# A change to a kernel

A Trainium2 kernel in Tile. Each change is traced through the code before it is run; then its result is given, and at the end why.

## The inputs

From the reference program:

~~~python
D_MODEL = 2048
BATCH = 1
SEQ = 256
DEPTH = 1
N_HEADS = 16
N_KV_HEADS = 4
HEAD_DIM = 128
ROPE_DIM = HEAD_DIM // 4
ROPE_THETA = 500000.0
IDX_HEADS = 16
IDX_DIM = 64
IDX_ROPE_DIM = IDX_DIM // 4
TOPK_MAX = 256
Q_BLOCK = 128
D_INNER = 2 * D_MODEL
SSM_HEAD_DIM = 64
SSM_HEADS = D_INNER // SSM_HEAD_DIM
SSM_GROUPS = 8
SSM_STATE = 128
CONV_WIDTH = 4
CHUNK = 128
CONV_CH = D_INNER + 2 * SSM_GROUPS * SSM_STATE
D_FF = 5504
LN_EPS = 1e-5
RMS_EPS = 1e-5
DEEPNORM_ALPHA = (2 * DEPTH) ** 0.25
DEEPNORM_BETA = (8 * DEPTH) ** -0.25
IN_WIDTHS = (N_HEADS * HEAD_DIM, N_KV_HEADS * HEAD_DIM, N_KV_HEADS * HEAD_DIM,
             IDX_HEADS * IDX_DIM, IDX_DIM, IDX_HEADS,
             D_INNER, CONV_CH, SSM_HEADS, 2 * D_MODEL)
W_IN_TOTAL = sum(IN_WIDTHS)
kernel_name = "hybrid_dsa_mamba2_macaron_deepnorm"
_first_inputs = setup_inputs
~~~

The reference program's inputs, by name, type and shape:

~~~text
x: float32 [1, 256, 2048]
ln1_g: float32 [1, 2048]
ln1_b: float32 [1, 2048]
ffn1_w_gu: float32 [1, 2048, 11008]
ffn1_w_down: float32 [1, 5504, 2048]
w_in: float32 [1, 2048, 18576]
conv_w: float32 [1, 4, 6144]
conv_b: float32 [1, 6144]
dt_bias: float32 [1, 64]
A_log: float32 [1, 64]
D_skip: float32 [1, 64]
ssm_norm_w: float32 [1, 4096]
w_o_attn: float32 [1, 2048, 2048]
w_o_ssm: float32 [1, 4096, 2048]
w_out: float32 [1, 2048, 2048]
ln2_g: float32 [1, 2048]
ln2_b: float32 [1, 2048]
ffn2_w_gu: float32 [1, 2048, 11008]
ffn2_w_down: float32 [1, 5504, 2048]
ln3_g: float32 [1, 2048]
ln3_b: float32 [1, 2048]
~~~

## The kernel

This version passes the check below. Parts that the changes do not touch are left out, as marked.

~~~python
import math
from contextlib import ExitStack
import numpy as np
import concourse.bass as bass
import concourse.tile as tile
from concourse import mybir
from concourse._compat import with_exitstack
F32 = mybir.dt.float32
FR = mybir.dt.float32r
I32 = mybir.dt.int32
AF = mybir.ActivationFunctionType
ALU = mybir.AluOpType
AX = mybir.AxisListType
P = 128
S = 256
NT = 2
D = 2048
DC = D // P
DFF = 5504
FC = DFF // P
DI = 4096
G = 8
NH = 64
N_HEADS = 16
N_KV = 4
IDX_HEADS = 16
N_TOP = 64
ALPHA = 2.0 ** 0.25
LN_EPS = 1e-5
RMS_EPS = 1e-5
NEG_CAUSAL = -2.0e38
NEG_TAKEN = -3.0e38
MASKED = -1.0e30
CHUNK = 2048
PIECE = 1024
TAIL = 3
HEAD = 4
LAST = 7
Q0, K0, V0, QI0, KI0, WI0 = 0, 2048, 2560, 3072, 4096, 4160
Z0 = 4176
XS0 = Z0 + DI
B0 = XS0 + DI
C0 = B0 + 1024
DT0 = C0 + 1024
GA0 = DT0 + NH
GS0 = GA0 + D
def _r(a, n):
    return np.arange(a, a + n)
def _gu_cols():
    out = []
    for b in range(0, DFF, 256):
        n = min(256, DFF - b)
        out.append(np.concatenate([_r(b, n), _r(DFF + b, n)]))
    return out
def _plain_cols(n, step=512):
    return [_r(b, step) for b in range(0, n, step)]
def _normed_cols():
    return _plain_cols(D)[:-1] + [_r(D - 512, 256), _r(D - 256, 256)]
def _in_cols():
    att = np.concatenate([_r(QI0, 512), _r(KI0, 64), _r(WI0, 16), _r(DT0, 64), _r(QI0 + 512, 512), _r(K0, 512),
                          _r(V0, 512), _r(Q0, 2048)])
    cuts = [0, 512, 912] + [912 + 512 * i for i in range(1, 7)] + [4240]
    blocks = {"att": [att[a:b] for a, b in zip(cuts[:-1], cuts[1:])]}
    blocks["ga"] = [_r(GA0 + c, 512) for c in range(0, D, 512)]
    blocks["gs"] = [_r(GS0 + c, 512) for c in range(0, D, 512)]
    ssd = []
    for g in range(G):
        ssd.append(np.concatenate([_r(B0 + 128 * g, 128), _r(C0 + 128 * g, 128)]))
        ssd.append(_r(XS0 + 512 * g, 512))
        ssd.append(_r(Z0 + 512 * g, 512))
    blocks["ssd"] = ssd
    return blocks
IN_ORDER = ("att", "ga", "ssd", "gs")
def _chunks(nk, n, lead=False):
    pk = PIECE // n
    ck = CHUNK // n // pk * pk
    out, k = [], 0
    while k < nk:
        c = min(ck // 2 if lead and k < ck else ck, nk - k)
        out.append((k, c))
        k += c
    return out
def _offsets(cols, nk):
    offs, at = [], 0
    for c in cols:
        offs.append((at, nk, len(c)))
        at += nk * len(c) * P
    return offs
class Gemm:
    def __init__(self, w, off, nk, n, act, done, name, start=None, lead=False):
        self.w, self.off, self.nk, self.n, self.act, self.done, self.name = w, off, nk, n, act, done, name
        self.start, self.lead = start, lead
@with_exitstack
def hybrid_layer(ctx: ExitStack, tc: tile.TileContext, A, out):
    nc = tc.nc
    consts = ctx.enter_context(tc.tile_pool(name="consts", bufs=1))
    slots = ctx.enter_context(tc.tile_pool(name="slots", bufs=8))
    rawp = ctx.enter_context(tc.tile_pool(name="rawp", bufs=3))
    splitp = ctx.enter_context(tc.tile_pool(name="splitp", bufs=4))
    tmp = ctx.enter_context(tc.tile_pool(name="tmp", bufs=1))
    psg = ctx.enter_context(tc.tile_pool(name="psg", bufs=4, space=bass.MemoryType.PSUM))
    psa = ctx.enter_context(tc.tile_pool(name="psa", bufs=4, space=bass.MemoryType.PSUM))
    dram = ctx.enter_context(tc.tile_pool(name="dram", bufs=1, space=bass.MemoryType.DRAM))
    ctx.enter_context(tc.manual_schedule())
    uid = [0]
    def nm(s):
        uid[0] += 1
        return f"{s}_{uid[0]}"
    def slot(shape, dt=F32, name="slot"):
        return slots.tile(shape, dt, name=nm(name), tag="slot")
    def unit(i, shape=(P, 512), dt=F32):
        return tmp.tile(list(shape), dt, name=nm(f"u{i}"), tag=f"u{i}")
    def aux(shape=(P, 512)):
        return psa.tile(list(shape), F32, name=nm("aux"), tag="aux")
    cst = consts.tile([P, 384], F32, name="cst")
    par = consts.tile([P, 336], F32, name="par")
    rows = consts.tile([P, 192], F32, name="rows")
    ident = cst[:, 0:128]
    tri = cst[:, 128:256]
    negT = cst[:, 256:384]
    lnp = par[:, 0:64].rearrange("p (k c) -> p k c", k=4)
    norm_w = par[:, 64:96]
    conv_w = par[:, 96:288].rearrange("p (c j) -> p c j", j=4)
# ... lines 124 to 127 left out
    def step():
        for ch in (fast, slow):
            while ch:
                try:
                    next(ch[0])
                    break
                except StopIteration:
                    ch.pop(0)
        for g in list(side):
            try:
                next(g)
            except StopIteration:
                side.remove(g)
    def drain(ch):
        while ch:
            for _ in ch[0]:
                pass
            ch.pop(0)
    def load(i, cut=0):
        pc = pieces[i]
        job, ck = pc["job"], pc["chunk"]
        if ck and "raw" not in pc:
            w = ck * job.n
            raw = pc["raw"] = rawp.tile([P, CHUNK], F32, name=nm("raw"), tag="raw")
            for a in range(0, w, cut or w):
                b = min(w, a + (cut or w))
                nc.sync.dma_start(raw[:, a:b], bass.AP(tensor=job.w.tensor,
                                                       offset=job.w.offset + job.off + pc["k0"] * job.n * P + a,
                                                       ap=[[w, P], [1, b - a]]))
    def high(i, cut=0):
# ... lines 158 to 164 left out
        hi = pc["at"][0] if "at" in pc else splitp.tile([P, PIECE], FR, name=nm("hi"), tag="hi")
        pc["hi"] = hi[:, :nk * n].rearrange("p (k n) -> p k n", n=n)
        for b in range(0, nk * n, cut or nk * n):
            c = slice(b, b + (cut or nk * n))
            nc.scalar.copy(hi[:, c], pc["src"][:, c])
    def low_(i, eng=None, cut=0):
        pc = pieces[i]
        n, nk = pc["job"].n, pc["nk"]
        lo = pc["at"][1] if "at" in pc else splitp.tile([P, PIECE], FR, name=nm("lo"), tag="lo")
        pc["lo"] = lo[:, :nk * n].rearrange("p (k n) -> p k n", n=n)
        src = pc["src"].rearrange("p (k n) -> p k n", n=n)
        for k in range(0, nk, cut or nk):
            ks = slice(k, k + (cut or nk))
            (eng or nc.vector).tensor_sub(pc["lo"][:, ks], src[:, ks], pc["hi"][:, ks].bitcast(F32))
    def split_to(ih, il):
        ih, il = min(len(pieces) - 1, ih), min(len(pieces) - 1, il)
        while state["hi"] <= ih or state["lo"] <= il:
            if state["hi"] <= ih:
                high(state["hi"])
                state["hi"] += 1
            if state["lo"] <= il and state["lo"] < state["hi"]:
                low_(state["lo"])
                state["lo"] += 1
    def add_job(job):
        pk = PIECE // job.n
        job.first = len(pieces)
        for c0, cn in _chunks(job.nk, job.n, job.lead):
            for k0 in range(c0, c0 + cn, pk):
                pieces.append(dict(job=job, k0=k0, nk=min(pk, c0 + cn - k0), chunk=cn if k0 == c0 else 0))
        job.count = len(pieces) - job.first
    def begin(j):
        j.ps = [psg.tile([P, 512], F32, name=nm("ps"), tag="ps") for _ in range(NT)]
        if j.start:
            fast.append(j.start())
# ... lines 199 to 211 left out
    def run_pieces(j, a, b):
        for i in range(j.first + a, j.first + b):
            split_to(i + 3, i + 2)
            step()
            mm(i, range(NT))
    def run(jobs_, skip=0):
        for j in jobs_:
            if not skip:
                begin(j)
            run_pieces(j, skip, j.count)
            skip = 0
            j.done(j.ps)
    eps = consts.tile([P, 1], F32, name="eps")
    nc.gpsimd.memset(eps, LN_EPS)
    def root_table():
        d = tmp.tile([P, 1], F32, name=nm("dummy"), tag="dummy")
        nc.scalar.activation(d, eps, AF.Sqrt)
    def ln_gather(stats, t):
        w = tmp.tile([P, 8], F32, name=nm("ve"), tag="ve", bufs=2)
        nc.vector.bn_aggr(w[:, 0:2], stats[:, t])
        nc.scalar.activation(w[:, 5:6], w[:, 1:2], AF.Sqrt, bias=eps)
        return w
    def ln_rest(w):
        mv, var, y, nmr, sd, a = w[:, 0:2], w[:, 2:3], w[:, 3:4], w[:, 4:5], w[:, 5:6], w[:, 6:7]
        nc.vector.tensor_scalar(var, mv[:, 1:2], LN_EPS, None, op0=ALU.add)
        nc.vector.reciprocal(y, sd)
        nc.vector.scalar_tensor_tensor(a, y, var, y, op0=ALU.mult, op1=ALU.mult)
        nc.vector.tensor_scalar(a, a, -0.5, 1.5, op0=ALU.mult, op1=ALU.add)
        nc.vector.tensor_mul(y, y, a)
        nc.vector.scalar_tensor_tensor(nmr, mv[:, 0:1], -1.0, y, op0=ALU.mult, op1=ALU.mult)
        return y, nmr
    def ln_stats(stats, t):
        return ln_rest(ln_gather(stats, t))
    def boundary(jl, jn, fin, which, scratch):
# ... lines 246 to 249 left out
        for i in range(HEAD):
            pieces[n + i]["at"] = [h[:, i] for h in heads]
        y, stats = fin["y"], fin["stats"]
        new, rs = {}, {}
        def norm(t, a, b, eng):
            yc = y[:, t, a * P:b * P]
            if eng is nc.scalar:
                nc.scalar.activation(yc, yc, AF.Identity, bias=rs[t][1], scale=rs[t][0])
            else:
                eng.tensor_scalar(yc, yc, rs[t][0], rs[t][1], op0=ALU.mult, op1=ALU.add)
        def turn(c, t):
            pt = [aux((P, 2, P)) for _ in range(2)]
            for k in range(4):
                nc.tensor.transpose(pt[k // 2][:, k % 2], y[:, t, (4 * c + k) * P:(4 * c + k + 1) * P], ident)
            f = unit(t + 2 * (c % 2), (P, 4, P))
            hi, lo = (v[:, 4 * c:4 * c + 4, t * P:(t + 1) * P] for v in (new["hi"], new["lo"]))
            def affine(k, eng):
                kc = 4 * c + k
                g, b = lnp[:, 2 * which, kc:kc + 1], lnp[:, 2 * which + 1, kc:kc + 1]
                if eng is nc.scalar:
                    nc.scalar.activation(f[:, k], pt[k // 2][:, k % 2], AF.Identity, bias=b, scale=g)
                else:
                    eng.tensor_scalar(f[:, k], pt[k // 2][:, k % 2], g, b, op0=ALU.mult, op1=ALU.add)
            def high_(k):
                nc.scalar.copy(hi[:, k], f[:, k])
            def rest_(k, eng):
                eng.tensor_sub(lo[:, k], f[:, k], hi[:, k].bitcast(F32))
            return affine, high_, rest_
        def turn_all(c, t, eng, low_eng):
            affine, high_, rest_ = turn(c, t)
            for k in range(4):
                affine(k, eng)
            high_(slice(0, 4))
            rest_(slice(0, 4), low_eng)
        for i in range(n - TAIL, n):
            mm(i, [0])
# ... lines 286 to 352 left out
        def rest():
            turn_all(3, 0, nc.vector, nc.gpsimd)
            turn_all(3, 1, nc.vector, nc.gpsimd)
            yield
        fast.append(rest())
        def store():
# ... lines 359 to 369 left out
            for t in range(NT):
                for cb in range(4):
                    cs = slice(cb * 512, (cb + 1) * 512)
                    nc.gpsimd.tensor_mul(y[:, t, cs], y[:, t, cs], gb[:, 0, cs])
                    yield
# ... lines 375 to 379 left out
    def with_norm(j, cb, res, fin):
        c0 = _normed_cols()[cb][0]
        cs = slice(c0, c0 + j.n)
        def load(c):
            w = len(_normed_cols()[c])
            at = _normed_cols()[c][0]
            fin["r", c] = [unit(4 + 2 * (c % 2) + t, (P, w)) for t in range(NT)]
            for t in range(NT):
                nc.scalar.dma_start(fin["r", c][t], res[t * P:(t + 1) * P, at:at + w])
        def start():
            if cb == 0:
                root_table()
                fin["y"] = slot([P, NT, D], F32, "y")
                fin["stats"] = tmp.tile([P, NT, 5, 6], F32, name=nm("stats"), tag="stats")
                load(0)
            if cb < len(_normed_cols()) - 1:
                load(cb + 1)
            yield
        def evac(t):
            yt = fin["y"][:, t, cs]
            nc.vector.scalar_tensor_tensor(yt, fin["r", cb][t], ALPHA, j.ps[t][:, :j.n], op0=ALU.mult, op1=ALU.add)
            nc.vector.bn_stats(fin["stats"][:, t, cb, :], yt)
        def done(ps):
            def work():
                for t in range(NT):
                    evac(t)
                    yield
            fast.append(work())
        j.start, j.evac, j.done = start, evac, done
        return j
    def ffn(wgu, wdn, get_act, res):
        ht = {}
        fin = {}
        def h_tiles(q):
            if q not in ht:
                nk = min(16, FC - 16 * q)
                ht[q] = (slot([P, nk, S], FR, "h_hi"), slot([P, nk, S], FR, "h_lo"))
            return ht[q]
        def gu_done(b, w):
            def f(ps):
                nf = w // P
                def work():
                    hs = [unit(t, (P, 256)) for t in range(NT)]
                    for t in range(NT):
                        nc.scalar.activation(hs[t][:, :w], ps[t][:, :w], AF.Silu)
                    yield
                    for t in range(NT):
                        nc.vector.scalar_tensor_tensor(hs[t][:, :w], hs[t][:, :w], 0.5, ps[t][:, w:2 * w],
                                                       op0=ALU.mult, op1=ALU.mult)
                    yield
                    pt = aux((P, 2, S))
                    for ff in range(nf):
                        for t in range(NT):
                            nc.tensor.transpose(pt[:, ff, t * P:(t + 1) * P], hs[t][:, ff * P:(ff + 1) * P], ident)
                    kc = 2 * b
                    hi, lo = h_tiles(kc // 16)
                    k_ = slice(kc % 16, kc % 16 + nf)
                    nc.scalar.copy(hi[:, k_], pt[:, :nf])
                    yield
                    nc.vector.tensor_sub(lo[:, k_], pt[:, :nf], hi[:, k_].bitcast(F32))
                fast.append(work())
            return f
        def h_act(kc):
            hi, lo = ht[kc // 16]
            return hi[:, kc % 16], lo[:, kc % 16]
# ... lines 445 to 451 left out
    def get_act(kc):
        return act["hi"][:, kc], act["lo"][:, kc]
    mx = {}
    sm = {n: consts.tile(sh, F32, name="sm_" + n) for n, sh in dict(
        wi=[P, NT, IDX_HEADS], dt=[P, NT, NH], a=[P, NT, NH], wx=[P, NH], ea=[P, NH], dh=[P, NH], na=[P, NT, NH]).items()}
    ATT_SEGS = [
# ... lines 458 to 467 left out
    def tables():
        at = slot([P, 320], F32, "tables")
        nc.scalar.dma_start(at, A["cst"][:, 384:704])
        mx["low"] = at[:, 0:128]
        mx["rope_q"] = at[:, 128:256].rearrange("p (t k r) -> p t k r", t=2, k=2)
        mx["rope_i"] = at[:, 256:320].rearrange("p (t k r) -> p t k r", t=2, k=2)
        yield
    def rope(ev, t, off, nh, hd):
        rot = hd // 4
        r = rot // 2
        tab = mx["rope_q" if hd == 128 else "rope_i"]
        u = unit(2, (P, 2, 256))
        xv = ev[:, off:off + nh * hd].rearrange("p (h d) -> p h d", d=hd)
        a = u[:, 0, :nh * rot].rearrange("p (h d) -> p h d", d=rot)
        b = u[:, 1, :nh * rot].rearrange("p (h d) -> p h d", d=rot)
# ... lines 483 to 487 left out
    WIDTH = {"ki": 64, "wi": 16, "dt": 64, "qi": 64, "q": 128, "k": 128, "v": 128}
    def att_done(b):
        segs = ATT_SEGS[b]
        def first():
            mx["qT"] = slot([P, N_HEADS, S], F32, "qT")
            kv = slot([P, 4096], F32, "kv")
            mx["kT"] = kv[:, 0:1024].rearrange("p (h s) -> p h s", s=S)
            mx["V"] = kv[:, 1024:2048].rearrange("p (t d) -> p t d", t=NT)
            mx["qiT"] = kv[:, 2048:4096].rearrange("p (h s) -> p h s", s=S)
            mx["kiT"] = tmp.tile([P, S], F32, name=nm("kiT"), tag="k1")
        def work(ps):
            evs = []
            spans = [(off, off + nh * WIDTH[k]) for k, _, nh, off in segs if k != "v"]
            c0, c1 = min(x[0] for x in spans), max(x[1] for x in spans)
            for t in range(NT):
                ev = unit(t)
                evs.append(ev)
                nc.scalar.copy(ev[:, c0:c1], ps[t][:, c0:c1])
                for k, h0, nh, off in segs:
                    if k == "v":
                        nc.scalar.copy(mx["V"][:, t, h0 * P:(h0 + nh) * P], ps[t][:, off:off + nh * P])
                    elif k == "wi":
                        nc.vector.tensor_copy(sm["wi"][:, t], ps[t][:, off:off + 16])
                    elif k == "dt":
                        nc.vector.tensor_add(sm["dt"][:, t], ps[t][:, off:off + 64], rows[:, 0:64])
                    elif k == "ki":
                        rope(ev, t, off, 1, 64)
                    else:
                        rope(ev, t, off, nh, 64 if k == "qi" else 128)
            if b == 1:
                slow.append(dt_work())
            yield
            yield
            for k, h0, nh, off in segs:
                if k == "ki":
                    u = unit(2, (P, NT, 128))
                    for t in range(NT):
                        nc.vector.tensor_copy(u[:, t].rearrange("p (r d) -> p r d", r=2),
                                              evs[t][:, None, off:off + 64].to_broadcast([P, 2, 64]))
                    yield
                    pt = aux((P, S))
                    for t in range(NT):
                        nc.tensor.transpose(pt[:, t * P:(t + 1) * P], u[:, t], ident)
                    nc.scalar.copy(mx["kiT"], pt)
                    yield
                elif k in ("q", "k", "qi"):
                    dst = mx[k + "T"]
                    h, ncol = (h0 // 2, nh // 2) if k == "qi" else (h0, nh)
                    for c in range(0, ncol, 2):
                        pt = aux((P, 2, S))
                        for i in range(2):
                            for t in range(NT):
                                nc.tensor.transpose(pt[:, i, t * P:(t + 1) * P],
                                                    evs[t][:, off + (c + i) * P:off + (c + i + 1) * P], ident)
                        nc.scalar.copy(dst[:, h + c:h + c + 2], pt)
                        yield
            if b == 2:
                slow.append(indexer())
            if b == 5:
                slow.append(attention())
        def f(ps):
            if b == 0:
                first()
            fast.append(work(ps))
        return f
    def dt_work():
        w = unit(6, (P, 4, 2 * NH))
        x_ = sm["dt"].rearrange("p t h -> p (t h)")
        e, s, s2, acc = (w[:, i] for i in range(4))
# ... lines 557 to 581 left out
        nc.tensor.matmul(pa[:, 2], tri[:, 127:128].to_broadcast([P, P]), dta[:, 0], start=True, stop=True)
        nc.scalar.copy(sm["a"], pa[:, 0:2])
        nc.scalar.mul(sm["na"], pa[:, 0:2], -1.0)
        nc.vector.tensor_sub(sm["wx"], pa[:, 2], sm["a"][:, 0])
# ... lines 586 to 592 left out
        for t in range(NT):
            nc.tensor.transpose(pt[:NH, t], sm["a"][:, t], ident)
        at = unit(6, (P, NT, P))
        nc.scalar.copy(at[:NH], pt[:NH])
        yield
        nc.scalar.dma_start(adr.rearrange("t h l -> h t l"), at[:NH])
    def indexer():
        sc = mx["sc"] = unit(4, (P, NT, S))
        am = mx["am"] = unit(5, (P, NT, S))
        low = mx["low"]
        for t in range(NT):
            nk = (t + 1) * P
            nh = 512 // nk
            for h0 in range(0, IDX_HEADS, 2 * nh):
                lgs = [aux((P, nh, nk)) for _ in range(2)]
                for j in range(nh):
                    for o in range(2):
                        hp = slice(64 * o, 64 * o + 64)
                        nc.tensor.matmul(lgs[o][:, j], mx["qiT"][hp, h0 // 2 + j, t * P:(t + 1) * P],
                                         mx["kiT"][hp, :nk], start=True, stop=True)
                rs = [unit((3, 6)[o], (P, nh, nk)) for o in range(2)]
                for o in range(2):
                    nc.scalar.activation(rs[o], lgs[o], AF.Relu, scale=64 ** -0.5 * IDX_HEADS ** -0.5)
                yield
                for o in range(2):
                    for j in range(nh):
                        h = h0 + 2 * j + o
                        w = sm["wi"][:, t, h:h + 1]
                        if h == 0:
                            nc.vector.tensor_scalar(sc[:, t, :nk], rs[o][:, j], w, None, op0=ALU.mult)
                        else:
                            nc.vector.scalar_tensor_tensor(sc[:, t, :nk], rs[o][:, j], w, sc[:, t, :nk],
                                                           op0=ALU.mult, op1=ALU.add)
                    if o == 0:
                        yield
            dg = slice(t * P, nk)
            row = sc[:, t, :nk]
            fill = unit(6, (P, P))
            nc.vector.tensor_scalar(fill, low, -1.0, -NEG_CAUSAL, op0=ALU.add, op1=ALU.mult)
            nc.vector.tensor_mul(sc[:, t, dg], sc[:, t, dg], low)
            nc.vector.tensor_add(sc[:, t, dg], sc[:, t, dg], fill)
            yield
            for i in range(N_TOP // 8):
                m8 = tmp.tile([P, 8], F32, name=nm("m8"), tag="m8", bufs=2)
# ... lines 637 to 644 left out
    def attention():
        mx["at_hi"] = slot([P, N_HEADS, S], FR, "at_hi")
        mx["at_lo"] = slot([P, N_HEADS, S], FR, "at_lo")
        todo = [(kv, t) for kv in range(N_KV) for t in range(NT)]
        live, n = [], 0
        while todo or live:
            if todo and n % 5 == 0:
                live.append(attend(*todo.pop(0)))
            n += 1
            for u in list(live):
                try:
                    next(u)
                except StopIteration:
                    live.remove(u)
            yield
    def attend(kv, t):
        scale = P ** -0.5
        nk = (t + 1) * P
        nh = 512 // nk
        ts_ = slice(t * P, nk)
        st = tmp.tile([P, 3, 4], F32, name=nm("st"), tag="st", bufs=2)
        pr, sps = [], []
        for j0 in range(0, 4, nh):
            sp = aux((P, nh, nk))
            for j in range(nh):
                nc.tensor.matmul(sp[:, j], mx["qT"][:, 4 * kv + j0 + j, ts_], mx["kT"][:, kv, :nk],
                                 start=True, stop=True)
            sps.append((j0, sp))
        for j0, sp in sps:
            p_ = unit(6 + j0 // 2, (P, nh, nk))
            nc.vector.tensor_add(p_, sp, mx["am"][:, t, None, :nk].to_broadcast([P, nh, nk]))
            nc.vector.tensor_reduce(st[:, 0, j0:j0 + nh], p_, axis=AX.X, op=ALU.max)
            pr += [p_[:, j] for j in range(nh)]
            if j0 + nh < 4:
                yield
        nc.vector.tensor_scalar(st[:, 0], st[:, 0], -scale, None, op0=ALU.mult)
        yield
        for j in range(4):
            nc.scalar.activation(pr[j], pr[j], AF.Exp, bias=st[:, 0, j:j + 1], scale=scale,
                                 accum_out=st[:, 1, j:j + 1])
        yield
        nc.vector.reciprocal(st[:, 2], st[:, 1])
        for j in range(4):
            nc.vector.tensor_scalar(pr[j], pr[j], st[:, 2, j:j + 1], None, op0=ALU.mult)
        yield
        pv, pend = None, []
        for c in range(t + 1):
            pt = aux((P, 4, P))
            for j in range(4):
                nc.tensor.transpose(pt[:, j], pr[j][:, c * P:(c + 1) * P], ident)
            pT = unit(4 - c, (P, 4, P))
            nc.scalar.copy(pT, pt)
            pend.append(pT)
            if c:
                pv = aux((P, 4, P))
                nc.tensor.matmul(pv, mx["V"][:, 0, kv * P:(kv + 1) * P], pend[0], start=True, stop=False)
            yield
        if pv is None:
            pv = aux((P, 4, P))
        nc.tensor.matmul(pv, mx["V"][:, t, kv * P:(kv + 1) * P], pend[t], start=t == 0, stop=True)
        yield
        hi, lo = mx["at_hi"][:, 4 * kv:4 * kv + 4, ts_], mx["at_lo"][:, 4 * kv:4 * kv + 4, ts_]
        nc.scalar.copy(hi, pv)
        yield
        nc.vector.tensor_sub(lo, pv, hi.bitcast(F32))
    def ga_done(cb):
        def work(ps):
            if cb == 0:
                mx["ga"] = slot([P, NT, D], F32, "ga")
            for t in range(NT):
                nc.scalar.activation(mx["ga"][:, t, cb * 512:(cb + 1) * 512], ps[t], AF.Tanh, scale=0.5)
                yield
        return lambda ps: fast.append(work(ps))
    def gs_done(cb):
        def work(ps):
            mx["gs", cb] = [unit((2, 0, 4, 6)[cb] + t) for t in range(NT)]
            for t in range(NT):
                nc.scalar.activation(mx["gs", cb][t], ps[t], AF.Tanh, scale=0.5)
                yield
        return lambda ps: fast.append(work(ps))
    def oa_done(cb):
        def work(ps):
            for t in range(NT):
                m = mx["ga"][:, t, cb * 512:(cb + 1) * 512]
                nc.vector.scalar_tensor_tensor(m, m, 1.0, ps[t], op0=ALU.add, op1=ALU.mult)
                yield
        return lambda ps: fast.append(work(ps))
    def os_done(cb):
        cs = slice(cb * 512, (cb + 1) * 512)
        def work(ps):
            if cb == 0:
                mx["m_hi"] = slot([P, DC, S], FR, "m_hi")
                mx["m_lo"] = slot([P, DC, S], FR, "m_lo")
            for t in range(NT):
                g = mx["gs", cb][t]
                nc.vector.scalar_tensor_tensor(g, g, 1.0, ps[t], op0=ALU.add, op1=ALU.mult)
            yield
            for t in range(NT):
                m = mx["ga"][:, t, cs]
                (nc.gpsimd if t == 0 else nc.vector).tensor_add(m, m, mx["gs", cb][t])
            yield
            low = None
            for c in range(4 * cb, 4 * cb + 4, 2):
                pt = aux((P, 2, S))
                for i in range(2):
                    for t in range(NT):
                        nc.tensor.transpose(pt[:, i, t * P:(t + 1) * P],
                                            mx["ga"][:, t, (c + i) * P:(c + i + 1) * P], ident)
                if low:
                    low()
                hi, lo = mx["m_hi"][:, c:c + 2], mx["m_lo"][:, c:c + 2]
                nc.scalar.mul(hi, pt, 0.5)
                low = lambda lo=lo, pt=pt, hi=hi: nc.vector.scalar_tensor_tensor(
                    lo, pt, 0.5, hi.bitcast(F32), op0=ALU.mult, op1=ALU.subtract)
                yield
            low()
        return lambda ps: fast.append(work(ps))
    zz = {}
    bct = {}
    def conv_steps(evs, c0, cts, dst, a):
        pt = aux((P, 2, S))
        for i in range(2):
            for t in range(NT):
                nc.tensor.transpose(pt[:, i, t * P:(t + 1) * P], evs[t][:, (c0 + i) * P:(c0 + i + 1) * P], ident)
        for i, ct in enumerate(cts):
            nc.scalar.activation(a[:, i], pt[:, i], AF.Identity, bias=conv_b[:, ct:ct + 1],
                                 scale=conv_w[:, ct, 3:4])
        yield
        for n, (j, i) in enumerate(((2, 0), (2, 1), (1, 0), (1, 1), (0, 0), (0, 1))):
            d, ct = 3 - j, cts[i]
            nc.vector.scalar_tensor_tensor(a[:, i, d:], pt[:, i, :S - d], conv_w[:, ct, j:j + 1], a[:, i, d:],
                                           op0=ALU.mult, op1=ALU.add)
            if n == 2:
                yield
        yield
        nc.scalar.activation(dst, a, AF.Tanh, scale=0.5)
        yield
        nc.vector.scalar_tensor_tensor(dst, dst, 1.0, a, op0=ALU.add, op1=ALU.mult)
        yield
    def bc_done(g):
        def work(ps):
            if "ssd" not in mx:
                mx["ssd"] = slot([P, 8, 512], F32, "ssd")
            ev = unit(3, (P, NT, 256))
            for t in range(NT):
                nc.scalar.copy(ev[:, t], ps[t][:, :256])
            bct[g] = mx["ssd"][:, 6 + g % 2].rearrange("p (c s) -> p c s", c=2)
            yield
            yield from conv_steps([ev[:, t] for t in range(NT)], 0, (32 + g, 40 + g), bct[g], unit(2, (P, 2, S)))
        return lambda ps: fast.append(work(ps))
    def x_done(g):
        return lambda ps: side.append(ssd(g, ps))
    def z_done(g):
        def work(ps):
            zz[g] = mx["ssd"][:, 4:6]
            for t in range(NT):
                nc.scalar.activation(zz[g][:, t], ps[t], AF.Tanh, scale=0.5)
            yield
            for t in range(NT):
                nc.vector.scalar_tensor_tensor(zz[g][:, t], zz[g][:, t], 1.0, ps[t], op0=ALU.add, op1=ALU.mult)
                yield
        return lambda ps: fast.append(work(ps))
    def ssd(g, ps):
        half = g // 4
        buf = mx["ssd"]
        xs = buf[:, 0:2].rearrange("p a (c s) -> p (a c) s", s=S)
        dec = buf[:, 2:4].rearrange("p a (h l) -> p (a h) l", l=P)
        hs = slice(8 * g, 8 * g + 8)
        h8 = lambda v: v.rearrange("p (h d) -> p h d", d=64)
        bc8 = lambda v: v[:, :, None].to_broadcast([P, 8, 64])
        tsl = [slice(t * P, (t + 1) * P) for t in range(NT)]
        bT, cT = bct[g][:, 0], bct[g][:, 1]
        v = {}
        def evac():
            if g % 4 == 0:
                mx["s_hi", half] = slot([P, 16, S], FR, "s_hi")
                mx["s_lo", half] = slot([P, 16, S], FR, "s_lo")
            v["ev"] = [unit(t) for t in range(NT)]
            for t in range(NT):
                nc.scalar.copy(v["ev"][t], ps[t])
        def conv(q):
            if q not in v:
                v[q] = conv_steps(v["ev"], 2 * q, (4 * g + 2 * q, 4 * g + 2 * q + 1), xs[:, 2 * q:2 * q + 2],
                                  unit(2 + q, (P, 2, S)))
            next(v[q])
        def decay_load(t):
            nc.scalar.dma_start(dec, bass.AP(tensor=adr.tensor, offset=adr.offset + (t * NH + 8 * g) * P,
                                             ap=[[0, P], [P, 8], [1, P]]))
        def decay_mask():
            nc.gpsimd.tensor_add(dec, dec, negT[:, None, :].to_broadcast([P, 8, P]))
        def decay_exp(t, q):
            for j in range(4 * q, 4 * q + 4):
                nc.scalar.activation(dec[:, j], dec[:, j], AF.Exp, bias=sm["na"][:, t, 8 * g + j:8 * g + j + 1])
        def heads(t):
            px = aux()
            for c in range(4):
                nc.tensor.transpose(px[:, c * P:(c + 1) * P], xs[:, c, tsl[t]], ident)
            v["xdt", t], v["xd", t] = unit(t), unit(4 + t)
            nc.vector.tensor_mul(h8(v["xdt", t]), h8(px), bc8(sm["dt"][:, t, hs]))
            nc.scalar.copy(v["xd", t], px)
        def skip(t):
            nc.gpsimd.tensor_mul(h8(v["xd", t]), h8(v["xd", t]), bc8(sm["dh"][:, hs]))
        def cross(t):
            pcb = aux((P, 2, P))
            nc.tensor.matmul(pcb[:, 0], bT[:, tsl[t]], cT[:, tsl[t]], start=True, stop=True)
            if t == 0:
                v["small"] = tmp.tile([P, 2, P], F32, name=nm("cb"), tag="k1")
                nc.tensor.transpose(pcb[:, 1], bT[:, 0:P], ident)
                nc.scalar.copy(v["small"][:, 1], pcb[:, 1])
            nc.scalar.mul(v["small"][:, t], pcb[:, 0], 0.25)
        def weigh():
            v["xw"] = unit(6)
            nc.gpsimd.tensor_mul(h8(v["xw"]), h8(v["xdt", 0]), bc8(sm["wx"][:, hs]))
        def mix(t):
            nc.gpsimd.tensor_mul(dec, dec, v["small"][:, t, None, :].to_broadcast([P, 8, P]))
        def to_state():
            pst = aux()
            nc.tensor.matmul(pst, v["small"][:, 1], v["xw"], start=True, stop=True)
            v["st"] = unit(7)
            nc.scalar.copy(v["st"], pst)
        def diag(t):
            v["py"] = aux()
            for h in range(8):
                nc.tensor.matmul(v["py"][:, h * 64:(h + 1) * 64], dec[:, h], v["xdt", t][:, h * 64:(h + 1) * 64],
                                 start=True, stop=True, skip_group_check=True)
        def add_diag(t):
            nc.vector.tensor_add(v["xd", t], v["py"], v["xd", t])
        def from_state():
            po = aux()
            nc.tensor.matmul(po, cT[:, tsl[1]], v["st"], start=True, stop=True)
            v["yo"] = unit(6)
            nc.vector.tensor_mul(h8(v["yo"]), h8(po), bc8(sm["ea"][:, hs]))
        def add_state():
            nc.gpsimd.tensor_add(v["xd", 1], v["xd", 1], v["yo"])
        def gate(t):
            nc.gpsimd.tensor_mul(v["xd", t], v["xd", t], zz[g][:, t])
        def square(t):
            v["rs"] = tmp.tile([P, 4], F32, name=nm("rs"), tag="rs", bufs=2)
            nc.scalar.activation(unit(6), v["xd", t], AF.Square, accum_out=v["rs"][:, 0:1])
        def rms():
            x_, y, a = (v["rs"][:, i:i + 1] for i in range(3))
            nc.vector.tensor_scalar(x_, x_, 1.0 / (4 * 512), RMS_EPS, op0=ALU.mult, op1=ALU.add)
            nc.vector.tensor_scalar(y.bitcast(I32), x_.bitcast(I32), 1, None, op0=ALU.logical_shift_right)
            nc.vector.tensor_scalar(y.bitcast(I32), y.bitcast(I32), -1.0, float(0x5F3759DF), op0=ALU.mult,
                                    op1=ALU.add)
            for it in range(3):
                nc.gpsimd.tensor_mul(a, y, y)
                nc.gpsimd.tensor_mul(a, a, x_)
                nc.gpsimd.tensor_scalar(a, a, -0.5, 1.5, op0=ALU.mult, op1=ALU.add)
                nc.gpsimd.tensor_mul(y, y, a)
            nc.gpsimd.tensor_scalar(y, y, 0.5, None, op0=ALU.mult)
            v["r"] = y
        def normed(t):
            nc.scalar.mul(v["xd", t], v["xd", t], v["r"])
        def put_hi(t):
            v["yt"] = aux((P, 4, P))
            for c in range(4):
                nc.tensor.transpose(v["yt"][:, c], v["xd", t][:, c * P:(c + 1) * P], ident)
            for c in range(4):
                nc.scalar.activation(mx["s_hi", half][:, 4 * (g % 4) + c, tsl[t]], v["yt"][:, c], AF.Identity,
                                     scale=norm_w[:, 4 * g + c:4 * g + c + 1])
        def put_lo(t):
            for c in range(4):
                k = 4 * (g % 4) + c
                nc.vector.scalar_tensor_tensor(mx["s_lo", half][:, k, tsl[t]], v["yt"][:, c],
                                               norm_w[:, 4 * g + c:4 * g + c + 1],
                                               mx["s_hi", half][:, k, tsl[t]].bitcast(F32),
                                               op0=ALU.mult, op1=ALU.subtract)
        plan = (
            (0, evac), (1, decay_load, 0), (1, conv, 0), (2, conv, 0), (2, conv, 1), (3, conv, 0), (3, conv, 1),
            (3, decay_mask), (4, conv, 0), (4, conv, 1), (5, conv, 0), (5, decay_exp, 0, 0), (5, conv, 1),
            (6, conv, 1), (7, decay_exp, 0, 1), (8, heads, 0), (8, cross, 0), (9, mix, 0), (9, heads, 1),
            (9, weigh), (10, skip, 0), (11, to_state), (11, diag, 0), (12, add_diag, 0), (12, cross, 1),
            (12, decay_load, 1), (13, gate, 0), (14, square, 0), (14, decay_mask), (15, rms), (15, decay_exp, 1, 0),
            (16, decay_exp, 1, 1), (17, mix, 1), (17, from_state), (18, normed, 0), (18, skip, 1), (19, put_hi, 0),
            (20, put_lo, 0), (20, diag, 1), (21, add_diag, 1), (22, add_state), (22, gate, 1), (23, square, 1),
            (24, rms), (26, normed, 1), (27, put_hi, 1), (28, put_lo, 1))
        for n in range(29):
            for at, f, *args in plan:
                if at == n:
                    f(*args)
            yield
    def plain(w, key_act, nk, done, cols=_plain_cols(D)):
        return [Gemm(w, off, k, n, key_act, done(i), "w") for i, (off, k, n) in enumerate(_offsets(cols, nk))]
    def from_mx(name):
        def f(kc):
            if name == "s":
                return mx["s_hi", kc // 16][:, kc % 16], mx["s_lo", kc // 16][:, kc % 16]
            return mx[name + "_hi"][:, kc], mx[name + "_lo"][:, kc]
        return f
    ic = _in_cols()
    gin = {k: [(A["in_" + k], o) for o in _offsets(ic[k], DC)] for k in IN_ORDER}
    def in_jobs(key, done, sel=slice(None)):
        return [Gemm(w, o[0], o[1], o[2], get_act, done(i), key) for i, (w, o) in list(enumerate(gin[key]))[sel]]
    def ssd_done(i):
        return (bc_done, x_done, z_done)[i % 3](i // 3)
    x = A["x"]
    scr1 = dram.tile([S, D], F32, name="scr1")
    scr2 = dram.tile([S, D], F32, name="scr2")
    adr = dram.tile([NT, NH, P], F32, name="adr")
    f1, fin1 = ffn(A["gu1"], A["dn1"], get_act, x)
    j_att = in_jobs("att", att_done)
    j_ga = in_jobs("ga", ga_done)
    j_gs = in_jobs("gs", gs_done)
    j_s0 = in_jobs("ssd", ssd_done, slice(0, 12))
    j_s1 = in_jobs("ssd", ssd_done, slice(12, 24))
    j_oa = plain(A["oa"], from_mx("at"), DC, oa_done)
    j_os = plain(A["os"], from_mx("s"), DI // P, os_done)
    fin2 = {}
    j_ow = plain(A["ow"], from_mx("m"), DC, lambda cb: None, _normed_cols())
    for cb, j in enumerate(j_ow):
        with_norm(j, cb, scr1, fin2)
    f2, fin3 = ffn(A["gu2"], A["dn2"], get_act, scr2)
    f1[0].lead = True
    for js in (f1, j_att, j_ga, j_s0, j_oa, j_s1, j_gs, j_os, j_ow, f2):
        for j in js:
            add_job(j)
    xr = slot([P, DC, S], F32, "xr")
    act["hi"] = slot([P, DC, S], FR, "x_hi")
    act["lo"] = slot([P, DC, S], FR, "x_lo")
    def x_load(a, b):
        nc.sync.dma_start(xr[:, a:b], A["xT"][:, a:b])
    def x_split(a, b):
        nc.scalar.copy(act["hi"][:, a:b], xr[:, a:b])
        nc.vector.tensor_sub(act["lo"][:, a:b], xr[:, a:b], act["hi"][:, a:b].bitcast(F32))
    x_load(0, 1)
    load(0, 512)
    x_load(1, 2)
    x_split(0, 1)
    high(0, 512)
    low_(0, cut=1)
    x_split(1, 2)
    state["hi"] = state["lo"] = 1
    for q in range(1, 3):
        x_load(2 * q, 2 * q + 2)
        x_split(2 * q, 2 * q + 2)
        split_to(q, q)
    for q in range(3, 5):
        x_load(2 * q, 2 * q + 2)
    def x_rest():
        for q in range(3, 8):
            x_split(2 * q, 2 * q + 2)
            if q + 2 < 8:
                x_load(2 * q + 4, 2 * q + 6)
            yield
    side.append(x_rest())
    nc.scalar.dma_start(cst, A["cst"][:, 0:384])
    nc.scalar.dma_start(par, A["par"])
    r = A["rows"]
    nc.scalar.dma_start(rows, bass.AP(tensor=r.tensor, offset=r.offset, ap=[[0, P], [1, 192]]))
    def run_to_norm(js, beside=None):
        run(js[:-1])
        begin(js[-1])
        if beside:
            fast.append(beside)
        run_pieces(js[-1], 0, js[-1].count - TAIL)
    run_to_norm(f1, tables())
    boundary(f1[-1], j_att[0], fin1, 0, scr1)
    run(j_att[1:])
    run(j_ga)
    run(j_s0)
    run(j_oa)
    run(j_s1)
    run(j_gs)
    drain(slow)
# ... lines 1010 to 1016 left out
    def last_rows():
        for cb in range(4):
            for k in range(2):
                nc.scalar.dma_start(gb[:, k, cb * 512:(cb + 1) * 512],
                                    bass.AP(tensor=r.tensor, offset=r.offset + (4 + k) * D + cb * 512,
                                            ap=[[0, P], [1, 512]]))
            yield
# ... lines 1024 to 1029 left out
    def scaled(t, cols):
        nc.gpsimd.tensor_mul(y[:, t, cols], y[:, t, cols], gain[:, cols])
    def scale_rows():
        for _ in range(3):
            yield
        for c0, c1 in ((0, 512), (512, 1024), (1024, 1536), (1536, 1792)):
            for t in range(NT):
                scaled(t, slice(c0, c1))
            yield
    side.append(scale_rows())
# ... lines 1040 to 1042 left out
    for i in range(4, LAST):
        pieces[n - LAST + i]["at"] = [h[:, i - 4] for h in heads]
    split_to(n - 1, n - 1)
    drain(fast)
    drain(side)
    def finish(t):
        jl.evac(t)
        scaled(t, slice(D - 256, D))
        w = tmp.tile([P, 8], F32, name=nm("ve"), tag="ve", bufs=2)
        mv, var, inv, neg, sd, a = w[:, 0:2], w[:, 2:3], w[:, 3:4], w[:, 4:5], w[:, 5:6], w[:, 6:7]
# ... lines 1053 to 1060 left out
        nc.gpsimd.tensor_mul(inv, inv, a)
        blocks = [slice(c, c + 512) for c in (1536, 0, 512, 1024)]
        for cols in blocks:
            yt = y[:, t, cols]
            nc.vector.scalar_tensor_tensor(yt, gain[:, cols], neg, yt, op0=ALU.mult, op1=ALU.add)
        for k, cols in enumerate(blocks):
            yt = y[:, t, cols]
            if k == 0:
                nc.scalar.mul(yt, yt, inv)
                nc.gpsimd.tensor_add(yt, yt, shift[:, cols])
            else:
                nc.vector.scalar_tensor_tensor(yt, yt, inv, shift[:, cols], op0=ALU.mult, op1=ALU.add)
            nc.sync.dma_start(out[t * P:(t + 1) * P, cols], yt)
# ... lines 1074 to 1077 left out
def pack(w, cols, lead=False):
    nk = w.shape[0] // P
    out = []
    for b, c in enumerate(cols):
        wb = w[:, c].reshape(nk, P, len(c)).transpose(1, 0, 2)
        out += [wb[:, k:k + n].reshape(-1) for k, n in _chunks(nk, len(c), lead and b == 0)]
    return np.concatenate(out)
def _consts():
    c = np.zeros((P, 704), np.float32)
    i = np.arange(P)
    c[:, 0:128] = np.eye(P)
    c[:, 128:256] = i[:, None] <= i[None, :]
    c[:, 256:384] = np.where(i[:, None] <= i[None, :], 0.0, MASKED)
    c[:, 384:512] = i[None, :] <= i[:, None]
    for at, rot in ((512, 32), (640, 16)):
        inv = (1.0 / (500000.0 ** (np.arange(0, rot, 2, dtype=np.float32) / np.float32(rot)))).astype(np.float32)
        ang = np.arange(S, dtype=np.float32)[:, None] * inv[None, :]
        cs, sn = np.cos(ang).astype(np.float32), np.sin(ang).astype(np.float32)
        tab = np.stack([np.concatenate([cs, cs], 1), np.concatenate([-sn, sn], 1)], 1)
        c[:, at:at + 4 * rot] = tab.reshape(2, P, 2 * rot).transpose(1, 0, 2).reshape(P, 4 * rot)
    return c
def _cols128(v):
    return v.reshape(-1, P).T
def layout(i):
    f = lambda n: np.asarray(i[n])
    x = f("x")[0]
    d = {"x": x, "xT": x.T.reshape(DC, P, S).transpose(1, 0, 2)}
# ... lines 1105 to 1114 left out
    d["cst"] = _consts()
    d["par"] = np.concatenate(
        [_cols128(f(n)[0]) for n in ("ln1_g", "ln1_b", "ln2_g", "ln2_b", "ssm_norm_w")]
        + [f("conv_w")[0].T.reshape(48, P, 4).transpose(1, 0, 2).reshape(P, 192), _cols128(f("conv_b")[0])], axis=1)
    d["rows"] = np.concatenate([f("dt_bias")[0], f("A_log")[0], f("D_skip")[0]])
    d["lnrows"] = np.stack([f(n)[0] for n in ("ln1_g", "ln1_b", "ln2_g", "ln2_b", "ln3_g", "ln3_b")])
    return {k: np.ascontiguousarray(v) for k, v in d.items()}
def kernel(**inputs):
    import concourse.bacc as _bacc
    from concourse.bass_utils import run_bass_kernel_spmd as _run
    nc = _bacc.Bacc("TRN2", target_bir_lowering=False, num_devices=1)
    arrays, args = {}, {}
    for name, a in layout(inputs).items():
        arrays[f"in_{name}_dram"] = a
        args[name] = nc.dram_tensor(f"in_{name}_dram", a.shape, mybir.dt.from_np(a.dtype), kind="ExternalInput").ap()
    out = nc.dram_tensor("out_0_dram", (S, D), F32, kind="ExternalOutput").ap()
# ... lines 1131 to 1135 left out
~~~

## The check

Each version is built for the chip and then run in the instruction-level simulator with its race detector on. The run must end, and the outputs must be finite and agree with the reference within bounds. A version can fail by a data race, a semaphore race, a deadlock, NaN or inf, wrong values, a read of memory that it has not written, or a refusal by the build. The simulator fills memory that was never written with NaN and refuses most reads of bytes that still belong to an earlier tile. Tile gives a tile its slot at its first write; tiles of one tag take their slots in the order in which the code first writes them, while other ready work may be reordered; a deadlock over slots is found when the kernel is built. The race detector takes semaphore waits and drains, with what follows from them, as order. Queue order serves between TensorE's matmuls and transposes, except in the row-tile case below; on another engine it does not order a compute instruction's write after an earlier compute instruction's read, whatever the distance. It also counts as data races, when nothing orders them, two engines on one PSUM bank and 32-partition quadrant, reads included; two matmuls from different row tiles of one tiling mode into one bank and quadrant; and two Pool instructions in which different Q7 cores both read or both write the same 16 partitions, the cores being counted from each operand's start partition. A wait on an engine's compute instruction covers its earlier compute instructions. Most reads of SBUF or PSUM bytes last written under another tensor's name are refused, padding included.

## Change 1, to the kernel above

~~~diff
--- before.py
+++ after.py
@@ -64,10 +64,11 @@
     blocks["ga"] = [_r(GA0 + c, 512) for c in range(0, D, 512)]
     blocks["gs"] = [_r(GS0 + c, 512) for c in range(0, D, 512)]
     ssd = []
-    for g in range(G):
-        ssd.append(np.concatenate([_r(B0 + 128 * g, 128), _r(C0 + 128 * g, 128)]))
-        ssd.append(_r(XS0 + 512 * g, 512))
-        ssd.append(_r(Z0 + 512 * g, 512))
+    for g in range(0, G, 2):
+        ssd.append(np.concatenate([_r(c + 128 * h, 128) for h in (g, g + 1) for c in (B0, C0)]))
+        for h in (g, g + 1):
+            ssd.append(_r(XS0 + 512 * h, 512))
+            ssd.append(_r(Z0 + 512 * h, 512))
     blocks["ssd"] = ssd
     return blocks
 IN_ORDER = ("att", "ga", "ssd", "gs")
@@ -781,16 +782,18 @@
         yield
         nc.vector.scalar_tensor_tensor(dst, dst, 1.0, a, op0=ALU.add, op1=ALU.mult)
         yield
-    def bc_done(g):
+    def bc_done(pair):
         def work(ps):
             if "ssd" not in mx:
                 mx["ssd"] = slot([P, 8, 512], F32, "ssd")
-            ev = unit(3, (P, NT, 256))
-            for t in range(NT):
-                nc.scalar.copy(ev[:, t], ps[t][:, :256])
-            bct[g] = mx["ssd"][:, 6 + g % 2].rearrange("p (c s) -> p c s", c=2)
-            yield
-            yield from conv_steps([ev[:, t] for t in range(NT)], 0, (32 + g, 40 + g), bct[g], unit(2, (P, 2, S)))
+            ev = [unit(2 + t) for t in range(NT)]
+            for t in range(NT):
+                nc.scalar.copy(ev[t], ps[t])
+            yield
+            for i in range(2):
+                g = 2 * pair + i
+                bct[g] = mx["ssd"][:, 6 + i].rearrange("p (c s) -> p c s", c=2)
+                yield from conv_steps(ev, 2 * i, (32 + g, 40 + g), bct[g], unit(0, (P, 2, S)))
         return lambda ps: fast.append(work(ps))
     def x_done(g):
         return lambda ps: side.append(ssd(g, ps))
@@ -937,7 +940,8 @@
     def in_jobs(key, done, sel=slice(None)):
         return [Gemm(w, o[0], o[1], o[2], get_act, done(i), key) for i, (w, o) in list(enumerate(gin[key]))[sel]]
     def ssd_done(i):
-        return (bc_done, x_done, z_done)[i % 3](i // 3)
+        pair, k = i // 5, i % 5
+        return bc_done(pair) if k == 0 else (x_done, z_done)[(k - 1) % 2](2 * pair + (k - 1) // 2)
     x = A["x"]
     scr1 = dram.tile([S, D], F32, name="scr1")
     scr2 = dram.tile([S, D], F32, name="scr2")
@@ -946,8 +950,8 @@
     j_att = in_jobs("att", att_done)
     j_ga = in_jobs("ga", ga_done)
     j_gs = in_jobs("gs", gs_done)
-    j_s0 = in_jobs("ssd", ssd_done, slice(0, 12))
-    j_s1 = in_jobs("ssd", ssd_done, slice(12, 24))
+    j_s0 = in_jobs("ssd", ssd_done, slice(0, 10))
+    j_s1 = in_jobs("ssd", ssd_done, slice(10, 20))
     j_oa = plain(A["oa"], from_mx("at"), DC, oa_done)
     j_os = plain(A["os"], from_mx("s"), DI // P, os_done)
     fin2 = {}
~~~

### Trace

1. Diff in order.
   - `_in_cols`: the "ssd" list goes from 24 blocks (256, 512 and 512 wide per group) to 20 blocks per layout, all 512 wide: BC of a pair, then X, Z, X, Z.
   - `bc_done`: takes a pair. `ev` becomes `unit(2)` and `unit(3)`, the work tile becomes `unit(0)`, and two `conv_steps` runs go to rows 6 and 7 of `mx["ssd"]`.
   - `ssd_done`: maps i by `i // 5` and `i % 5`.
   - `j_s0`, `j_s1`: slices 0..10 and 10..20.

2. Do columns and callbacks agree? Pair 0 block 0 is B0, C0, B1, C1, 128 each. In `conv_steps`, `c0 = 2 * i` selects columns 0..255 for i=0 (B0, C0) and 256..511 for i=1 (B1, C1), with channel tiles `(32 + g, 40 + g)`. Block i=1 gives x_done(0), i=2 z_done(0), i=3 x_done(1), i=4 z_done(1). A middle trip, i=10, gives bc_done(2), and the last, i=19, gives pair 3, k=4, z_done(7). The first slice holds groups 0..3, so `s_hi` half 0 is complete before `j_os`. Indices are right. `layout` is partly left out, so whether it packs from `_in_cols` is not visible.

3. Shapes and weights: n=512 gives pk=2 and ck=4, so 16 k-tiles become 8 pieces. `unit(2)` is [128,512], the full `ps[t]`. `unit(0, (P, 2, S))` is also 512 fp32. Operands stay on ACT, DVE and PE, and PSUM is read by ACT and DVE only. Space does not grow.

4. Pacing. `run_pieces` calls `step()` once per piece. Each `step()` advances the head of `fast` once, the head of `slow` once, then every generator in `side`, oldest first. Before the change a BC block had 256 columns, pk=4, hence 4 pieces. The distance from one `x_done` to the next was Z 8 + BC 4 + X 8 = 20 steps. Now, inside a pair, it is Z 8 + X 8 = 16 steps. Between pairs it is Z 8 + BC 8 + X 8 = 24.

5. Does the plan of `ssd(g)` tolerate a start of `ssd(g+1)` at its n=16? Group 0 starts at step 0 (first piece of Z0), and group 1 at step 16 (first piece of Z1). Both are in `side`, group 0 first. At distance 20, group 0's `(20, diag, 1)` ran just before group 1's `(0, evac)`, an exact fit. At distance 16:
   - step 9: `heads(1)` writes `v["xdt", 1] = unit(1)` of group 0.
   - step 16: group 1's `evac` makes `unit(0)` and `unit(1)` and writes both with `nc.scalar.copy(v["ev"][t], ps[t])`.
   - step 20: group 0's `diag(1)` reads `v["xdt", t][:, h * 64:(h + 1) * 64]`, the old `u1` tile.
   
   The `tmp` pool has bufs=1, so the new `u1` tile gets its slot only once every accessor of the old one is finished, the later `diag(1)` among them.

6. Does that close into a cycle? On PE, group 1's `conv(0)` at step 17 transposes `evs[1]`, which needs the copy into the new `u1`. That transpose stands before `diag(1)` of step 20 on the same queue. So the ACT copy waits for `diag(1)` on PE, and `diag(1)` stands behind transposes that wait for the copy. Under `tc.manual_schedule()` the code's order is presumably kept, since the whole plan is paced by hand. That gives a cycle over slots.

7. Could a scheduler move `diag(1)` forward? Its operands are `dec` and `xdt1`, neither derived from group 1's `ev`, so freedom to reorder might get past step 6. The values would then matter. `dec` is `buf[:, 2:4]`, one range shared by all groups. Group 0's `mix(1)` is at step 17. Group 1's `(1, decay_load, 0)` also falls at step 17, after it, and `decay_mask` at step 19. `diag(1)` at step 20 would multiply group 1's raw, masked decay rows instead of group 0's weights. At distance 20 the load came at 21, one step after `diag(1)`. So this fault would be wrong values if the build got through.

8. `zz`: `gate(1)` reads row 5 at step 22. Z1's job ends after step 23 and its tanh runs at step 24. This one closes by two steps.

9. Does the new `unit(0)` in `bc_done` fit? Count `fast` from the first piece of X0, with earlier work finished. next 1 copies `ev`. next 2 to 6 are i=0. next 7 starts i=1 and writes a new `u0` tile `a`. next 8 and 9 are the taps, next 10 is `nc.scalar.activation(dst, a, AF.Tanh...)`, and next 11 is the last multiply with `a`. X0 has 8 pieces, so `x_done(0)` appends after next 8. In the next step `fast` does next 9, then `side` runs `evac` of group 0, which first-writes a new `u0` tile. next 10 and 11 still read the old one, later in the code. On ACT the copy of `evac` stands before the Tanh, and its slot is free only after that Tanh: a second cycle, and an earlier one, already in pair 0. The old `work` took 6 nexts within the 8 pieces of X, and its tile was `unit(2)`.

10. Rows 6 and 7: from pair 1 on, row 7 is rewritten at group 1's n=25 (Tanh of i=1), while its last reader `from_state` is at n=17. Row 6's writer at n=20 meets group 0 long past its reads. These close. Old `ev` units 2 and 3 at n=16 follow group 1's conv tiles, last used at n=6, so these close as well.

11. Weighing. The earliest fault is `u0` at the first Z piece of pair 0: a tile's first write precedes, on the same ACT queue, one of the last uses of the tile it replaces. The `u1` overlap at distance 16 follows in every pair. Both are slot cycles found when the kernel is built. Wrong decay weights rank behind, reachable only if the scheduler reorders around both. The forecast is a deadlock over slots.

Verdict before the run: it deadlocks (chance of passing: 3 in 100).

### Result

The version deadlocked.

~~~text
DeadlockException: Deadlock detected!
Tile u0_1333_8267 (needed by I-8269, InstTensorCopy from kernel.py::827) is waiting for a slot of tag 'u0' of pool 'tmp' (bufs=1); all of that tag's slots are held by u0_1322_8215.
Tile raw_1354_8425 (needed by I-8426, InstDMACopy from kernel.py::155) is waiting for a slot of tag 'raw' of pool 'rawp' (bufs=3); all of that tag's slots are held by raw_1335_8283, raw_1344_8339, raw_1349_8384.
If the tiles on a line above must be live at the same time, raise bufs= for their tag or give some of them another tag.
  line 1135, in kernel: with tile.TileContext(nc) as tc:
~~~

## Trying a fix

Step 9 found it: `u0_1333_8267`, needed by I-8269 (the copy in `evac`), waits for `u0_1322_8215`, the second work tile of `bc_done`. The raw line is the stalled weight loads. Both convolutions must end within eight steps; the 16-step gap of steps 5 to 7 needs four more.

~~~diff
--- before.py
+++ after.py
@@ -791,8 +791,14 @@
                 nc.scalar.copy(ev[t], ps[t])
             yield
-            for i in range(2):
-                g = 2 * pair + i
-                bct[g] = mx["ssd"][:, 6 + i].rearrange("p (c s) -> p c s", c=2)
-                yield from conv_steps(ev, 2 * i, (32 + g, 40 + g), bct[g], unit(0, (P, 2, S)))
+            convs = []
+            for n in range(7):
+                if n in (0, 2):
+                    i = n // 2
+                    g = 2 * pair + i
+                    bct[g] = mx["ssd"][:, 6 + i].rearrange("p (c s) -> p c s", c=2)
+                    convs.append(conv_steps(ev, 2 * i, (32 + g, 40 + g), bct[g], unit(2 * i, (P, 2, S))))
+                for cv in convs:
+                    next(cv, None)
+                yield
         return lambda ps: fast.append(work(ps))
     def x_done(g):
@@ -923,4 +929,6 @@
             (20, put_lo, 0), (20, diag, 1), (21, add_diag, 1), (22, add_state), (22, gate, 1), (23, square, 1),
             (24, rms), (26, normed, 1), (27, put_hi, 1), (28, put_lo, 1))
+        for _ in range(4 * (g % 2)):
+            yield
         for n in range(29):
             for at, f, *args in plan:
~~~

The staggered convolutions end at next 8, before `evac`; the second takes `u2` once its transposes have read `ev`. Odd groups start four steps late, so starts lie 20 apart or more. Row 7 is rewritten at next 7, one step after the previous group's `from_state`. Group 7's `diag(1)` reads `u1` one step before `gs_done` writes it. These one-step margins and the left-out pacing of the attention work are the risk; no space is added. Chance of passing: 85 in 100.

The patched version passed the check.

The patched version passed, though it was not run on a chip. The patch cures the slot fault and keeps the paired blocks; it gives up four steps of early start for each odd group. That delay was not tested alone. "Both convolutions must end within eight steps" is too strong: only the uses of `u0` must precede `evac`, so moving `evac`'s tiles to other tags, if they are free at that point, would be another place to mend.

## Why change 1 failed

What decides the case is Tile's slot rule, together with the order of the code under `tc.manual_schedule()`: with `bufs=1`, a tag's next tile can be first written only after the last use of the tile before it. Before the change `bc_done` used no `u0` or `u1` tile at all, so `evac` could write both whatever the BC work was still doing.

On a chip. The build stops while the instructions are being ordered, so no program exists and nothing reaches a chip.

The trace in hindsight. The forecast was right, and step 9 decided it and holds. The result settles the doubt of step 6, which only presumed that the code's order is kept, for this pair of instructions.

The `u1` overlap of steps 5 and 6 and the `dec` overlap of step 7 were never run alone. The patched version has neither: an odd group's whole plan starts four steps later, so its `evac` comes in the same step as the even group's `diag(1)` and after it, and its `decay_load` one step later. Step 2 left packing open because part of `layout` is not printed; the patched version's correct values show that it agrees with the new blocks.

To carry over. When a hand-paced generator grows or jobs are regrouped, recount its advances against the pieces before the next generator starts, and check for every single-slot tag that the old tile's last use stands before the new tile's first write in code order.
